# A change to a kernel

A Trainium2 kernel in Tile. Each change is traced through the code before it is run; then its result is given, and at the end why.

## The inputs

From the reference program:

~~~python
D_MODEL = 1024
BATCH = 1
SEQ = 2048
DEPTH = 2
N_A_LAYERS = DEPTH // 2
N_B_LAYERS = DEPTH - N_A_LAYERS
SSM_EXPAND = 2
D_INNER = SSM_EXPAND * D_MODEL
SSM_HEAD_DIM = 64
SSM_HEADS = D_INNER // SSM_HEAD_DIM
SSM_GROUPS = 4
SSM_STATE = 128
CONV_WIDTH = 4
CHUNK = 256
CONV_DIM = D_INNER + 2 * SSM_GROUPS * SSM_STATE
SSM_IN_DIM = D_INNER + CONV_DIM + SSM_HEADS
MLA_HEADS = 16
QK_NOPE = 64
QK_ROPE = 32
V_HEAD = 64
Q_LORA = 384
KV_LORA = 256
ROPE_BASE = 10000.0
Q_BLOCK = 128
MLA_IN_DIM = Q_LORA + MLA_HEADS * V_HEAD
EPS = 1e-6
kernel_name = "yoco_mamba2_mla_hybrid"
~~~

The reference program's inputs, by name, type and shape:

~~~text
x: float32 [1, 2048, 1024]
positions: int32 [1, 2048]
g_pre: float32 [2, 1024]
ssm_w_in: float32 [1, 1024, 5152]
ssm_conv_w: float32 [1, 4, 3072]
ssm_conv_b: float32 [1, 3072]
ssm_dt_bias: float32 [1, 32]
ssm_A_log: float32 [1, 32]
ssm_D: float32 [1, 32]
ssm_g_out: float32 [1, 2048]
ssm_w_out: float32 [1, 2048, 1024]
kv_g_in: float32 [1024]
kv_w_down: float32 [1024, 288]
kv_g_latent: float32 [256]
kv_w_up: float32 [256, 2048]
mla_w_in: float32 [1, 1024, 1408]
mla_g_q: float32 [1, 384]
mla_w_uq: float32 [1, 384, 1536]
mla_w_out: float32 [1, 1024, 1024]
g_final: float32 [1024]
~~~

## The kernel

This version passes the check below. Parts that the changes do not touch are left out, as marked.

~~~python
import heapq
from collections import deque
from contextlib import ExitStack
import numpy as np
import concourse.bass as bass
import concourse.tile as tile
from concourse import mybir
from concourse._compat import with_exitstack
F32 = mybir.dt.float32
F32R = mybir.dt.float32r
BF16 = mybir.dt.bfloat16
F16 = mybir.dt.float16
# ... lines 13 to 18 left out
P = 128
T = 2048
D = 1024
DI = 2048
G = 4
H = 32
NH = 16
EPS = 1e-6
TB = 512
NB = T // TB
KD = D // P
# ... lines 30 to 34 left out
SZ = 4
EV0 = ['big', 'Xp', 'big', 'Sp', 'wsp']
EV1 = ['big', 'yT', 'Xp', 'big', 'Sp']
# ... lines 38 to 44 left out
RANKS = {
# ... lines 46 to 54 left out
    "E": "4820 7032 5941 11903 -484 5049 -1687 -1139 6364 6439 10885 -3760 3896 2631 1947 -2878 "
# ... lines 56 to 79 left out
    "D": "17214 3965 5505 -3742 ",
# ... lines 81 to 96 left out
PACKED = (("ident", P), ("triu", P), ("mask", P), ("g0", KD), ("go", 16), ("cw", 96), ("cb", 24),
          ("g1", KD), ("gk", KD), ("gkl", 2), ("gqs", 3), ("inv", 1),
          ("dtb", H), ("ea", H), ("Dsk", H))
PACK = sum(n for _, n in PACKED)
C1, C2, C3 = 6.28125, 1.93500518798828125e-3, 3.01991598196e-7
class Pace:
# ... lines 103 to 107 left out
        self.slot, self.order, self.coming, self.sums = {}, [], [], []
# ... lines 109 to 133 left out
    def issue(self, e, task, busy, delay=0.0, after=None):
# ... lines 135 to 137 left out
        if after:
            self.at(self.until[e] + delay, after, *task[1:])
# ... lines 140 to 143 left out
    def run(self):
        while True:
# ... lines 146 to 153 left out
            while self.coming and self.coming[0][0] <= self.now:
                _, _, f, args = heapq.heappop(self.coming)
# ... lines 156 to 158 left out
    def fits(self, task):
        kind, n, *at = task
        if kind == "E":
# ... lines 162 to 178 left out
    def tensor(self):
        if self.sums and self.spare["ps"]:
            return self.do_Y(self.sums.pop())
# ... lines 182 to 192 left out
    def do_S(self, n, j, c):
# ... lines 194 to 196 left out
        if j == c == 0:
            self.ready["SP"].append(("D", n))
        self.issue("PE", ("S", n, j, c), 3 * (w / 2.4 + 2.5) + 60 * (c == qb), 200,
                   lambda *t: self.ready["DVE"].append(("M", *t)))
    def do_D(self, n):
        self.issue("SP", ("D", n), (1200, 1200, 1800, 600)[self.jobs[n][1]])
# ... lines 203 to 208 left out
    def do_N(self, n, j):
        qb = self.jobs[n][1]
        self.issue("DVE", ("N", n, j), 250 if qb else 70, 120,
                   lambda n, j: self.ready["ACT"].extend(("E", n, j, c) for c in range(qb + 1)))
    def do_E(self, n, j, c):
        self.take("Pr", n, j, c)
        self.issue("ACT", ("E", n, j, c), 245 + self.width(n, j, c) * 0.832, 175, self.scored_out)
# ... lines 216 to 221 left out
        at = n if n >= 4 * NH - 4 else n // 4 * 4 + 3
# ... lines 223 to 326 left out
class Net:
# ... lines 328 to 331 left out
    def name(self, s):
        self.n += 1
        return f"{s}_{self.n}"
    def t(self, pool, tag, shape, dt=F32, bufs=None):
        return pool.tile(shape, dt, name=self.name(tag), tag=tag, bufs=bufs)
# ... lines 337 to 359 left out
    def split(self, hi, lo, src, scale=None):
        nc = self.nc
        if scale is None:
            nc.scalar.activation(hi, src, AF.Copy)
            nc.vector.tensor_tensor(lo, src, hi.bitcast(F32), ALU.subtract)
        else:
            nc.scalar.activation(hi, src, AF.Copy, scale=scale)
            nc.vector.scalar_tensor_tensor(lo, src, scale, hi.bitcast(F32), ALU.mult, ALU.subtract)
    def pair16(self, hi, lo, src, scale=1.0):
        self.nc.scalar.activation(hi, src, AF.Copy, scale=scale)
        self.nc.vector.scalar_tensor_tensor(lo, src, scale, hi, ALU.mult, ALU.subtract)
    def wunit(self, src, n, scale=None, norm=None):
        with self.tc.high_priority(AHEAD):
# ... lines 373 to 376 left out
            if norm is not None:
                self.nc.scalar.activation(w[1][:, :n], raw[:, :n], AF.Square,
                                          scale=1.0 if scale is None else scale, accum_out=norm)
            self.split(w[0][:, :n], w[1][:, :n], raw[:, :n], scale)
# ... lines 381 to 441 left out
    def dt_norm(self):
        nc, v = self.nc, self.nc.vector
        raw = self.t(self.wp, "wraw", [P, TB], bufs=WRAW)
        self.load_dt(raw)
        q = self.t(self.sp, "cacc", [P, TB], bufs=2)
        v.tensor_tensor(q[:, :KD * H], raw[:, :KD * H], raw[:, :KD * H], ALU.mult)
        v.tensor_reduce(self.nrm[:, :, 3 * G:3 * G + 1], q[:, :KD * H].rearrange("p (k c) -> p k c", k=KD),
                        AX.X, ALU.add)
    def load_dt(self, raw):
        self.nc.sync.dma_start(raw[:, :KD * H].rearrange("p (k c) -> p k c", k=KD),
# ... lines 452 to 495 left out
    def keep2(self, ks):
        nc, v, a = self.nc, self.nc.vector, self.a
        held = []
        for k in ks:
            rows = slice(k * P, (k + 1) * P)
            A, B = (self.t(self.hh, "hx", [P, D], bufs=4) for _ in range(2))
# ... lines 502 to 507 left out
            junk = self.t(self.wp, "wraw", [P, D], BF16, bufs=WRAW)
            for i, (x, g) in enumerate(((A, g1), (B[:, 0:384], g1), (B[:, 384:672], gk))):
                nc.scalar.activation(junk[:, :x.shape[1]], x, AF.Square, scale=g, accum_out=n[:, i:i + 1])
            f = self.row_power(n, 3, self.e2[:, k:k + 1], (g1, gk))
            wide = junk[:, 512:768].rearrange("p (j h i) -> p j h i", j=2, h=8)
            for j in range(2):
                x = junk[:, 256 + 16 * j:272 + 16 * j]
                v.tensor_copy(wide[:, j], x.unsqueeze(1).to_broadcast([P, 8, 16]))
            yield
            self.col_norms(junk[:, 512:768], 2, self.nkr, k == 0)
            for x, g, at in ((B[:, 384:672], 2, KV2), (B[:, 0:384], 1, CQ2),
# ... lines 519 to 523 left out
                if len(held) > 1:
                    nc.sync.dma_start(*held.pop(0))
                yield
        nc.sync.dma_start(*held.pop(0))
# ... lines 528 to 556 left out
    def channel_powers(self):
# ... lines 558 to 567 left out
        v.tensor_copy(row, r.unsqueeze(1).to_broadcast([1, 8, 16]))
# ... lines 569 to 589 left out
    def keep_up(self):
        nc, v, a = self.nc, self.nc.vector, self.a
        held = []
        for k in range(5):
            key = k < 2
            src, r0, gain, n0 = (a["kv_w_up"], k, self.gkl, 0) if key else (a["mla_w_uq"], k - 2, self.gqs, 4)
            rows, g = slice(r0 * P, (r0 + 1) * P), gain[:, r0:r0 + 1]
            A = self.t(self.hh, "hx", [P, D], bufs=4)
            nc.sync.dma_start(A, src[rows, 0:D])
            parts = [A]
            if not key:
                B = self.t(self.hh, "hx", [P, D], bufs=4)
                nc.sync.dma_start(B[:, 0:TB], src[rows, D:D + TB])
# ... lines 603 to 605 left out
            squares = [self.t(self.wp, "wraw", [P, D], BF16, bufs=WRAW)[:, :x.shape[1]] for x in parts]
            for i, x in enumerate(parts):
                nc.scalar.activation(squares[i], x, AF.Square, scale=g, accum_out=n[:, i:i + 1])
# ... lines 609 to 613 left out
            for i in range(2 if key else 3):
# ... lines 615 to 617 left out
                if len(held) > 1:
                    nc.sync.dma_start(*held.pop(0))
                yield
        nc.sync.dma_start(*held.pop(0))
# ... lines 622 to 627 left out
    def beside(parts, more):
        for main in parts:
            for _ in main:
                next(more, None)
                yield
        for _ in more:
            pass
    def w2(self, at, n, k, late=False):
# ... lines 636 to 648 left out
    def dt_pair(self, b):
        nc = self.nc
        w = self.t(self.wp, "wraw", [P, KD, 2, H], F16, bufs=WRAW)
        if b == 1:
            raw = self.t(self.wp, "wraw", [P, TB], bufs=WRAW)
            self.load_dt(raw)
            for k in range(KD):
                self.pair16(w[:, k, 0], w[:, k, 1], raw[:, k * H:(k + 1) * H], self.rw[:, k:k + 1])
# ... lines 657 to 660 left out
    def rsqrt(self, pool, ms, n):
# ... lines 662 to 668 left out
        for _ in range(3):
# ... lines 670 to 677 left out
    def rows_rms(self, tiles, junk, width):
        nc = self.nc
        ms = self.t(self.sm, "ms", [P, 4])
        for i, (x, j) in enumerate(zip(tiles, junk)):
            nc.scalar.activation(j, x, AF.Square, scale=float(width) ** -0.5,
                                 accum_out=ms[:, i:i + 1])
        return self.rsqrt(self.sm, ms[:, :len(tiles)], len(tiles))
    def transposed(self, tiles, k, tag="tr"):
        ps = self.t(self.pp, tag, [P, TB], bufs=4)
        for i, x in enumerate(tiles):
            self.nc.tensor.transpose(ps[:, i * P:(i + 1) * P], x[:, k * P:(k + 1) * P], self.ident)
        return ps
    def constants(self, cp):
        nc, a = self.nc, self.a
        self.pack = cp.tile([P, PACK], F32, name="pack")
        self.idb = cp.tile([P, P], BF16, name="idb")
        self.un2, self.unh2 = cp.tile([P, 1], F32, name="un2"), cp.tile([P, 1], F32, name="unh2")
        self.mk = cp.tile([P, P], BF16, name="mk")
        at = 0
        for name, n in PACKED:
            setattr(self, name, self.pack[:, at:at + n])
            at += n
    def layer_constants(self, cp):
        nc, a = self.nc, self.a
        nc.sync.dma_start(self.pack, a["c_pack"])
        wdt = self.t(self.wp, "wraw", [P, TB], bufs=WRAW)
        nc.sync.dma_start(wdt[:, :KD * H].rearrange("p (k c) -> p k c", k=KD),
                          a["ssm_w_in"][:, DI + 3072:].rearrange("(k p) c -> p k c", p=P))
        self.ones_r = cp.tile([P, P], F32R, name="ones")
        self.ones = self.ones_r.bitcast(F32)
        nc.vector.memset(self.ones, 1.0)
        self.halo = cp.tile([P, 24, 3], F32, name="halo")
        nc.vector.memset(self.halo, 0.0)
        self.halfpi = cp.tile([P, 1], F32, name="halfpi")
        nc.vector.memset(self.halfpi, TWO_PI / 4)
        self.wdt = self.t(self.wp, "wsp", [P, KD, 2, H], F32R, bufs=WSP)
        self.nrm = cp.tile([P, KD, 3 * G + 1], F32, name="nrm")
        self.rw = cp.tile([P, KD], F32, name="rw")
        self.nrmw = cp.tile([P, 32], F32, name="nrmw")
        self.gw = cp.tile([P, 16], F32, name="gw")
        self.unw = cp.tile([P, 1], F32, name="unw")
        self.xg = cp.tile([P, KD], F32, name="xg")
        self.e2 = cp.tile([P, KD], I32, name="e2")
        self.xg2 = cp.tile([P, KD], F32, name="xg2")
        self.e3 = cp.tile([P, 5], I32, name="e3")
        self.xg3 = cp.tile([P, 5], F32, name="xg3")
        self.unk, self.unq = cp.tile([P, 1], F32, name="unk"), cp.tile([P, 1], F32, name="unq")
        self.one16 = cp.tile([P, 1], BF16, name="one16")
        nc.vector.memset(self.one16, 1.0)
        qk = cp.tile([P, 41], F32, name="qk")
        self.nk, self.nq, self.nkr, self.ksc, self.qsc = (
            qk[:, i:i + n] for i, n in ((0, 9), (9, 12), (21, 2), (23, 9), (32, 9)))
        self.gkv = cp.tile([P, 2], F32, name="gkv")
        nc.vector.tensor_scalar(self.gkv, self.gkl, 16.0, None, ALU.mult)
        self.un = cp.tile([P, 1], F32, name="un")
        self.unh = cp.tile([P, 1], F32, name="unh")
        self.split(self.wdt[:, :, 0], self.wdt[:, :, 1], wdt[:, :KD * H].rearrange("p (k c) -> p k c", k=KD))
        nc.vector.tensor_scalar(self.cw, self.cw, 0.5, None, ALU.mult)
        nc.vector.tensor_scalar(self.cb, self.cb, 0.5, None, ALU.mult)
        nc.vector.tensor_scalar(self.gqs, self.gqs, 96.0 ** -0.5, None, ALU.mult)
        nc.scalar.activation(self.ea, self.ea, AF.Exp)
        nc.vector.tensor_copy(self.idb, self.ident)
        nc.vector.tensor_copy(self.mk, self.mask)
    def layers(self):
        with ExitStack() as ctx:
            tc = self.tc
            early = ExitStack()
            self.hh = early.enter_context(tc.tile_pool(name="hh", bufs=8, side="right"))
            self.wp = ctx.enter_context(tc.tile_pool(name="wp", bufs=4))
            self.sp = ctx.enter_context(tc.tile_pool(name="sp", bufs=2))
            cp = ctx.enter_context(tc.tile_pool(name="fc", bufs=1))
            self.fd = ctx.enter_context(tc.tile_pool(name="fd", bufs=2, space=DRAM))
            self.mamba(cp)
            self.mla(early)
# ... lines 752 to 758 stand in the diff
        for part in (self.prep(0, self.g0), self.steps(0), self.xbc(0, 0), self.zgate(0, 0)):
            for _ in part:
                pass
        for n, (b, g) in enumerate(items):
            parts, total = [], 0
            if n:
                parts.append(self.outp(*items[n - 1]))
                total += 8
            if n + 1 < len(items):
                parts += [self.xbc(*items[n + 1]), self.zgate(*items[n + 1])]
                if n > G:
                    parts[0:2] = parts[1::-1]
                elif n == G:
                    parts.insert(2, self.out_power())
                total += 24
            else:
                parts.append(self.mla_gate(0, 0))
                total += 8
            if g == G - 2 and b + 1 < NB:
                self.load_x(b + 1, self.a["x"][(b + 1) * TB:(b + 2) * TB])
                if b == 0:
                    parts = parts[1:] + parts[:1] + [self.row_scale()]
                parts += [self.prep16(b + 1, self.xg), self.steps(b + 1)]
                total += 3
            elif b == 0 and g == 1:
                self.dt_norm()
            elif g == G - 2:
                self.load_x(NB, self.h_d[0:TB])
                parts.append(self.prep16(NB, self.xg2))
                total += 2
            elif g == 0 and b == NB - 1:
                parts = [self.beside(parts, self.value_scale())]
            elif g == 1 and b == NB - 1:
                parts = [self.beside(parts, self.keep_up())]
            elif b == NB - 2:
                parts = [self.beside(parts, self.keep2({0: (0, 1, 2), 1: (3, 4, 5), 3: (6, 7)}[g]))]
            scan, done, step = self.ssd(b, g, items[n + 1] if n + 1 < len(items) else None), 0, 0
            for part in parts:
                for _ in part:
                    step += 1
                    while done * total < 20 * step and done < 20:
                        next(scan, None)
                        done += 1
            for _ in scan:
                pass
        self.tail = self.outp(*items[-1])
    def value_scale(self):
        nc, v = self.nc, self.nc.vector
        raw = [self.t(self.hh, "hx", [P, D], bufs=4) for _ in range(2)]
        mag = [self.t(self.hh, "hx", [P, D], F32R, bufs=4) for _ in range(2)]
        for k in range(2):
            nc.sync.dma_start(raw[k], self.a["kv_w_up"][k * P:(k + 1) * P, 1024:])
        yield
        for k in range(2):
            nc.scalar.activation(mag[k], raw[k], AF.Abs, scale=self.gkl[:, k:k + 1])
            yield
        for n in range(2):
            cs = slice(n * 512, (n + 1) * 512)
            ps = self.t(self.pp, "tr", [P, TB], bufs=4)
            for k in range(2):
                nc.tensor.matmul(ps, self.ones_r, mag[k][:, cs], start=k == 0, stop=k == 1)
            x = self.t(self.wp, "wraw", [P, TB], bufs=WRAW)
            v.tensor_scalar(x, ps, TINY, None, ALU.max)
            yield
            e, f = x.bitcast(I32), self.t(self.wp, "wraw", [P, TB], I32, bufs=WRAW)
            v.tensor_scalar(e, e, 23, None, ALU.logical_shift_right)
            v.tensor_scalar(f, e, -1, 264, ALU.mult, ALU.add)
            yield
            v.tensor_scalar(f, f, 23, None, ALU.logical_shift_left)
            v.tensor_scalar(e, e, -25, None, ALU.add)
            yield
            v.tensor_scalar(e, e, 23, None, ALU.logical_shift_left)
# ... lines 831 to 839 left out
    def load_x(self, b, src, tag="hx"):
        nc = self.nc
        self.xn[b] = xs = [self.t(self.hh, tag, [P, D], bufs=4) for _ in range(4)]
        for i in range(4):
            nc.sync.dma_start(xs[i], src[i * P:(i + 1) * P, :])
        r = self.rows_rms(xs, [self.t(self.sp, "yt", [P, D], BF16, bufs=2) for _ in xs], D)
        parts = 4 if b == 0 else 1
        for c in range(parts):
            for i, x in enumerate(xs):
                v = x[:, c * D // parts:(c + 1) * D // parts]
                if parts > 1 and i == 3:
                    nc.scalar.activation(v, v, AF.Copy, scale=r[:, i:i + 1])
                else:
                    nc.vector.tensor_scalar(v, v, r[:, i:i + 1], None, ALU.mult)
    def prep(self, b, gain):
        xs = self.xn.pop(b)
        self.xT[b] = []
        for k in range(KD):
            ps = self.transposed(xs, k)
            u = self.t(self.xq, "xT", [P, 2, TB], F32R, bufs=8)
            self.split(u[:, 0, :], u[:, 1, :], ps, gain[:, k:k + 1])
            self.xT[b].append(u)
            if k % 4 == 3:
                yield
    def prep16(self, b, factors, tag="tr", each=4):
        xs = self.xn.pop(b)
        self.xT[b] = []
        for k in range(KD):
            ps = self.transposed(xs, k, tag)
            if k % 2 == 0:
                u = self.t(self.xq, "xT", [P, 2, 2, TB], F16, bufs=8)
            w = u[:, k % 2]
            self.pair16(w[:, 0, :], w[:, 1, :], ps, factors[:, k:k + 1])
            self.xT[b].append(w)
            if k % each == each - 1:
                yield
    def xbc(self, b, g):
        nc, w_in, xT = self.nc, self.a["ssm_w_in"], self.xT[b]
        outs = []
        for chans, tag, bufs in (([16 + g, 20 + g], "BC", 4), ([4 * g + j for j in range(4)], "xs", 8)):
            banks = [self.t(self.pp, "mm", [P, TB], bufs=4) for _ in chans]
            def load(k, raw):
                rows = slice(k * P, (k + 1) * P)
# ... lines 883 to 897 left out
                    nc.scalar.activation(w[1], raw[:, :n], AF.Square, accum_out=self.nrm[:, k, at:at + 1])
                    self.split(*w, raw[:, :n])
                return w
            def product(bank, k, i, w, start, stop):
                s = slice(i * P, (i + 1) * P)
                self.mm3(bank, w[0][:, s], w[1][:, s], xT[k][:, 0, :], xT[k][:, 1, :], start, stop)
            def evacuate(bank, i):
                ch = chans[i]
                raw = self.t(self.sp, "craw", [P, TB + 3], bufs=3)
                nc.gpsimd.tensor_copy(raw[:, 0:3], self.halo[:, ch, :])
                nc.scalar.activation(raw[:, 3:], bank, AF.Copy, scale=self.un if b else 1.0)
                nc.gpsimd.tensor_copy(self.halo[:, ch, :], raw[:, TB:TB + 3])
                acc = self.t(self.sp, "cacc", [P, TB], bufs=2)
                wk = [self.cw[:, 4 * ch + k:4 * ch + k + 1] for k in range(4)]
                nc.scalar.activation(acc, raw[:, 0:TB], AF.Identity, scale=wk[0], bias=self.cb[:, ch:ch + 1])
                for k in range(1, 4):
                    nc.vector.scalar_tensor_tensor(acc, raw[:, k:k + TB], wk[k], acc, ALU.mult, ALU.add)
                o = self.t(self.sp, tag, [P, TB], bufs=bufs)
                nc.scalar.activation(o, acc, AF.Tanh)
                nc.vector.scalar_tensor_tensor(o, o, 1.0, acc, ALU.add, ALU.mult)
                outs.append(o)
            yield from self.sweep(KD, banks, weights, product, evacuate)
        self.conv[b, g] = outs
    def zgate(self, b, g):
        nc, xT = self.nc, self.xT[b]
        banks, out = [self.t(self.pp, "mm", [P, TB], bufs=4) for _ in range(4)], []
        def load(k, raw):
            nc.sync.dma_start(raw, self.a["ssm_w_in"][k * P:(k + 1) * P, g * 512:(g + 1) * 512])
        def weights(k):
            if b:
                return self.wpair(b, g, 0, 512, k, load)
            return self.wunit(self.a["ssm_w_in"][k * P:(k + 1) * P, g * 512:(g + 1) * 512], 512,
                              norm=self.nrm[:, k, 3 * g:3 * g + 1])
        def product(bank, k, i, w, start, stop):
            s = slice(i * P, (i + 1) * P)
            self.mm3(bank, xT[k][:, 0, s], xT[k][:, 1, s], *w, start, stop)
        def evacuate(bank, i):
            sz = self.t(self.sp, "sz", [P, TB], bufs=SZ)
            nc.scalar.activation(sz, bank, AF.Tanh, scale=self.unh if b else 0.5)
            nc.vector.scalar_tensor_tensor(sz, sz, 1.0, bank, ALU.add, ALU.mult)
            out.append(sz)
        yield from self.sweep(KD, banks, weights, product, evacuate)
        self.sz[b, g] = out
    def outp(self, b, g):
        nc, a, t0 = self.nc, self.a, b * TB
        if g == 0:
            self.hs[b] = [self.t(self.hh, "hs", [P, D], bufs=4) for _ in range(4)]
            for i in range(4):
                nc.sync.dma_start(self.hs[b][i], a["x"][t0 + i * P:t0 + (i + 1) * P, :])
        hs, yT, rr = self.hs[b], self.yT.pop((b, g)), self.rr.pop((b, g))
        for n in range(2):
            banks = [self.t(self.pp, "mm", [P, TB], bufs=4) for _ in range(4)]
            def weights(j):
                if b:
                    return self.opair(b, g, n, j)
                r0, at = g * 512 + j * P, 4 * g + j
                return self.wunit(a["ssm_w_out"][r0:r0 + P, n * 512:(n + 1) * 512], 512,
                                  self.go[:, at:at + 1], self.nrmw[:, 2 * at + n:2 * at + n + 1])
            def product(bank, j, i, w, start, stop):
                self.mm3(bank, yT[i][:, 0, j, :], yT[i][:, 1, j, :], *w, start, stop)
            def evacuate(bank, i):
                hv = hs[i][:, n * 512:(n + 1) * 512]
                nc.vector.scalar_tensor_tensor(hv, bank, rr[:, i:i + 1], hv, ALU.mult, ALU.add)
            yield from self.sweep(4, banks, weights, product, evacuate)
        if g == G - 1:
            for i in range(4):
                nc.sync.dma_start(self.h_d[t0 + i * P:t0 + (i + 1) * P, :], hs[i])
    def steps(self, b):
        nc, v, xT = self.nc, self.nc.vector, self.xT[b]
        ps = self.t(self.pp, "tr", [P, TB], bufs=4)
        w = self.dt_pair(b) if b else self.wdt
        for k in range(KD):
# ... lines 970 to 976 stand in the diff
        for c in range(4):
# ... lines 978 to 984 stand in the diff
            return x.unsqueeze(1).to_broadcast([P, 4, H])
        def v4(x):
            return x.rearrange("p (c h) -> p c h", c=4)
        v.tensor_tensor(v4(raw), both[:, :, 0], b4(self.dtb), ALU.add)
        v.tensor_tensor(v4(raw), both[:, :, 1], v4(raw), ALU.add)
        v.scalar_tensor_tensor(e, raw, -1.0, raw, ALU.mult, ALU.max)
        nc.scalar.activation(e, e, AF.Exp, scale=-1.0)
        v.tensor_scalar(q, e, 2.0, None, ALU.add)
        v.reciprocal(q, q)
        v.tensor_tensor(e, e, q, ALU.mult)
        v.tensor_tensor(q, e, e, ALU.mult)
        v.tensor_scalar(p, q, 2.0 / 17, 2.0 / 15, ALU.mult, ALU.add)
        for n in (13, 11, 9, 7, 5, 3, 1):
            v.tensor_tensor(p, p, q, ALU.mult)
            v.tensor_scalar(p, p, 2.0 / n, None, ALU.add)
        v.tensor_tensor(p, p, e, ALU.mult)
        dt = tmp("d_dt")
        v.scalar_tensor_tensor(dt, raw, 0.0, p, ALU.max, ALU.add)
        v.tensor_tensor(v4(dA), v4(dt), b4(self.ea), ALU.mult)
        ps = self.t(self.pp, "tr", [P, TB], bufs=4)
        nc.tensor.matmul(ps[:, 0:P], self.triu, dA, start=True, stop=True)
        nc.tensor.matmul(ps[:, P:2 * P], self.ones, dA, start=True, stop=True)
        nc.tensor.matmul(ps[:, 2 * P:3 * P], dA, self.triu, start=True, stop=True)
        ncum, ecum, dec, wend = tmp("d_cum"), tmp("d_ecum"), tmp("d_dec"), tmp("d_wend")
        nc.scalar.activation(ncum, ps[:, 0:P], AF.Copy, scale=-1.0)
        nc.scalar.activation(ecum, ncum, AF.Exp)
# ... lines 1011 to 1017 stand in the diff
        self.dtv[b] = dt, ncum, ecum, dec, wend, d
        yield
    def pair(self, tag, n, bufs):
        return self.t(self.sp, tag, [P, 2, n], F32R, bufs=bufs)
    def halves(self, u, x):
# ... lines 1023 to 1036 stand in the diff
        Bt, Ct = self.pair("Bt", P, 2), None
        self.split(Bt[:, 0], Bt[:, 1], pb[:, 0:P])
        if b + c:
            Ct = self.halves(self.pair("Ct", P, 2), CT[:, s])
        CB = self.t(self.sp, "CB", [P, P], bufs=2)
        nc.vector.tensor_tensor(CB, pb[:, P:2 * P], self.triu, ALU.mult)
        for h in range(8):
            act(E[:, h, :], E[:, h, :], AF.Relu, bias=ncum[:, h0 + h:h0 + h + 1])
        act(E, E, AF.Exp, scale=-1.0)
        nc.gpsimd.tensor_tensor(E, E, CB.unsqueeze(1).to_broadcast([P, 8, P]), ALU.mult)
        self.scan[b, g, c] = [E, Bt, Ct]
    def inputs(self, b, g, c):
        nc, v, act = self.nc, self.nc.vector, self.nc.scalar.activation
        dt, ncum, ecum, dec, wend, cumT = self.dtv[b]
        xs = self.conv[b, g][2:]
        s, h0 = slice(c * P, (c + 1) * P), c * H + g * 8
        def v8(x):
            return x.rearrange("p (h d) -> p h d", h=8)
        px = self.t(self.pp, "tr", [P, TB], bufs=4)
        for j in range(4):
            nc.tensor.transpose(px[:, j * P:(j + 1) * P], xs[j][:, s], self.ident)
        Xd, Xw = self.t(self.sp, "Xd", [P, TB], bufs=2), self.t(self.sp, "Xw", [P, TB], bufs=1)
        with self.tc.high_priority(20):
            v.tensor_tensor(v8(Xd), v8(px), dt[:, h0:h0 + 8].unsqueeze(2).to_broadcast([P, 8, 64]), ALU.mult)
# ... lines 1061 to 1069 stand in the diff
        nc, v, act = self.nc, self.nc.vector, self.nc.scalar.activation
        dt, ncum, ecum, dec, wend, cumT = self.dtv[b]
        ms, e2 = self.t(self.sm, "ms", [P, 4]), self.t(self.sm, "e2y", [P, 4], I32)
        self.yT[b, g] = []
# ... lines 1074 to 1079 stand in the diff
        if b:
            old = self.halves(self.pair("Sp", TB, 1), self.state[g])
        for c in range(4):
            h0 = c * H + g * 8
            later = (b, g, c + 1) if c < 3 else after and (*after, 0)
            def heads(x):
                return x[:, h0:h0 + 8].unsqueeze(2).to_broadcast([P, 8, 64])
            first = b == 0 and c == 0
            last = b == NB - 1 and c == 3
            if later:
                self.decays(*later)
            yield
            E, Bt, Ct, Xd, y, Xp = self.scan.pop((b, g, c))
            yi = self.t(self.pp, "tr", [P, TB], bufs=4)
            for h in range(8):
                hc = slice(h * 64, (h + 1) * 64)
# ... lines 1096 to 1108 stand in the diff
                if first:
                    st = self.state[g] = self.t(self.sp, f"st{g}", [P, TB], bufs=1)
                    v.tensor_copy(st, pst)
                else:
                    st = self.state[g]
                    nc.gpsimd.tensor_tensor(v8(st), v8(st), heads(dec), ALU.mult)
                    v.tensor_tensor(st, st, pst, ALU.add)
                if c < 3:
                    old = self.halves(self.pair("Sp", TB, 1), st)
            yield
            if later:
                self.inputs(*later)
            yield
            if b:
                v.scalar_tensor_tensor(y, y, self.un, szs[c], ALU.mult, ALU.mult)
            else:
                v.tensor_tensor(y, y, szs[c], ALU.mult)
            u = self.t(self.sp, "yt", [P, 2, TB], F16, bufs=2) if b else None
            junk = u[:, 1].bitcast(BF16) if b else self.t(self.sp, "yt", [P, TB], bufs=2)
            act(junk, y, AF.Square, scale=0.5 * 512.0 ** -0.5, accum_out=ms[:, c:c + 1])
            if b:
                v.tensor_scalar(e2[:, c:c + 1], ms[:, c:c + 1].bitcast(I32), 24, None, ALU.logical_shift_right)
                s = self.t(self.sm, "ys", [P, 1], I32)
                v.tensor_scalar(s, e2[:, c:c + 1], -1, 198, ALU.mult, ALU.add)
                v.tensor_scalar(s, s, 23, None, ALU.logical_shift_left)
                self.pair16(u[:, 0], u[:, 1], y, s.bitcast(F32))
                if c % 2 == 0:
                    two = self.t(self.sp, "yT", [P, 2, 8, P], F16, bufs=4)
                nc.sync.dma_start(two[:, c % 2], u.rearrange("p s c -> p (s c)"), transpose=True)
                self.yT[b, g].append(two[:, c % 2].rearrange("p (s j) t -> p s j t", s=2))
                yield
                continue
            ps = self.t(self.pp, "tr", [P, TB], bufs=4)
            for j in range(4):
                nc.tensor.transpose(ps[:, j * P:(j + 1) * P], y[:, j * P:(j + 1) * P], self.ident)
            u = self.t(self.sp, "yT", [P, 2, 4, P], F32R, bufs=4)
            self.split(u[:, 0], u[:, 1], ps.rearrange("p (j t) -> p j t", j=4))
            self.yT[b, g].append(u)
            yield
        r = self.rsqrt(self.sm, ms, 4)
        rr = self.t(self.sm, "rr", [P, 4])
        if b:
            v.tensor_scalar(e2, e2, 56, None, ALU.add)
            v.tensor_scalar(e2, e2, 23, None, ALU.logical_shift_left)
            v.scalar_tensor_tensor(rr, r, self.unw, e2.bitcast(F32), ALU.mult, ALU.mult)
        else:
            v.tensor_scalar(rr, r, 0.5, None, ALU.mult)
        self.rr[b, g] = rr
        del self.conv[b, g]
    def ev(self, dt=F16):
        self.evs = self.evs[1:] + self.evs[:1]
        tag = self.evs[0]
        if tag == "wsp":
            return self.t(self.wp, tag, [P, 2, TB], dt, bufs=WSP)
        bufs = {"big": 2, "yT": 4}.get(tag, 1)
        return self.t(self.sp, tag, [P, 2, TB], dt, bufs=bufs)
    def mla(self, early):
        def go(part, n=99):
            for _ in range(n):
                if next(part, self) is self:
                    break
        for b in range(NB):
            last = b == NB - 1
            if not last:
                self.load_x(NB + b + 1, self.h_d[(b + 1) * TB:(b + 2) * TB], "hs" if b == 1 else "hx")
            tables = self.rope_tables(b)
            self.evs = EV0 if b == 0 else EV1
            kv = self.mla_kv_down(b, tables)
            go(kv, 1)
            cq = self.mla_cq(b)
            go(cq, 1)
            go(kv)
            self.qT = []
# ... lines 1182 to 1192 left out
            after = iter(()) if last else self.prep16(NB + b + 1, self.xg2, "mm", 1)
            for n in range(8):
                go(main, 1)
                go(up, 1)
                if not last:
                    go(after, 1)
# ... lines 1199 to 1202 left out
            go(after)
            self.xT.pop(NB + b)
# ... lines 1205 to 1207 left out
    def rope_tables(self, b):
        nc, v = self.nc, self.nc.vector
        pi = self.t(self.sp, "yt", [P, TB], I32, bufs=2)
        nc.sync.dma_start(pi, self.a["positions"][b * TB:(b + 1) * TB].partition_broadcast(P))
        ang = self.t(self.sp, "sz", [P, TB], bufs=4)
# ... lines 1213 to 1220 left out
        cos = self.t(self.sp, "sz", [P, TB], bufs=4)
        v.scalar_tensor_tensor(cos, ang, -1.0, ang, ALU.mult, ALU.max)
        nc.scalar.activation(cos, cos, AF.Sin, scale=-1.0, bias=self.halfpi)
        nc.scalar.activation(ang, ang, AF.Sin)
        return cos, ang
    def rope(self, p1, p2, cos, sin, d1, d2, n, t0, scale):
        nc, v = self.nc, self.nc.vector
        for pa, fa, pb, fb, op, d in ((p1, cos, p2, sin, ALU.subtract, d1), (p1, sin, p2, cos, ALU.add, d2)):
            x = self.t(self.sp, "cacc", [P, TB], bufs=2)
            y = self.t(self.sp, "craw", [P, TB], bufs=3)
# ... lines 1231 to 1234 left out
            self.pair16(u[:n, 0, :], u[:n, 1, :], x[:n], scale[:n])
            nc.gpsimd.dma_start(d[:, :, t0:t0 + TB], u[:n])
    def token_gemm(self, xT, w, width, tag):
        banks = [self.t(self.pp, tag, [P, TB], bufs=4) for _ in range(4)]
        for k in range(KD):
            u = w(k)
            for i in range(4):
                s = slice(i * P, (i + 1) * P)
                self.mm3(banks[i][:, :width], xT[k][:, 0, s], xT[k][:, 1, s],
                         u[0][:, :width], u[1][:, :width], k == 0, k == KD - 1)
        return banks
    def latent(self, banks, width, total):
        nc = self.nc
        raw = [self.t(self.sp, "xs", [P, TB], bufs=8) for _ in range(4)]
        for i in range(4):
            nc.scalar.activation(raw[i][:, :total], banks[i][:, :total], AF.Copy, scale=self.un2)
        nrm = [x[:, :width] for x in raw]
        r = self.rows_rms(nrm, [self.t(self.sp, "yt", [P, D], BF16, bufs=2)[:, :width] for _ in raw], width)
# ... lines 1253 to 1255 left out
    def turned(self, nrm, factors, place):
        out = [[] for _ in factors]
# ... lines 1258 to 1264 left out
    def mla_kv_down(self, b, tables):
        nc = self.nc
        banks = self.token_gemm(self.xT[NB + b], lambda k: self.w2(KV2, 288, k), 288, "mm")
        nrm, raw = self.latent(banks, 256, 288)
        yield
        self.cT, self.cV = self.turned(nrm, (self.xg3[:, 0:2], 2048.0),
# ... lines 1271 to 1279 left out
    def mla_cq(self, b):
        banks = self.token_gemm(self.xT[NB + b], lambda k: self.w2(CQ2, 384, k), 384, "tr")
        nrm, _ = self.latent(banks, 384, 384)
        yield
        self.qT += self.turned(nrm, (self.xg3[:, 2:5],),
                               lambda: self.t(self.sp, "yT", [P, 2, TB], F16, bufs=4))[0]
    def mla_gate(self, b, n):
        nc, v, xT, t0 = self.nc, self.nc.vector, self.xT[NB + b], b * TB
        banks = [self.t(self.pp, "mm" if n == 0 else "tr", [P, TB], bufs=4) for _ in range(4)]
        def weights(k):
            return self.w2(GA2 + n * 1024, 512, k, b + n > 0)
        def product(bank, k, i, w, start, stop):
            s = slice(i * P, (i + 1) * P)
            self.mm3(bank, w[0][:, s], w[1][:, s], xT[k][:, 0, :], xT[k][:, 1, :], start, stop)
        def evacuate(bank, i):
            sz = self.t(self.sp, "xs", [P, TB], bufs=8)
            nc.scalar.activation(sz, bank, AF.Tanh, scale=self.unh2)
            v.scalar_tensor_tensor(sz, sz, 1.0, bank, ALU.add, ALU.mult)
            r0 = n * 512 + i * P
            (nc.sync if b == NB - 1 else nc.gpsimd).dma_start(self.gate_d[r0:r0 + P, t0:t0 + TB], sz)
        yield from self.sweep(KD, banks, weights, product, evacuate)
    def mla_up(self, b, tables):
        nc, cT, cV, t0 = self.nc, self.cT, self.cV, b * TB
        def bank(tag):
            return self.t(self.pp, tag, [P, TB], bufs=4)
        def chan(xT, u, i, tag):
            ps, s = bank(tag), slice(i * P, (i + 1) * P)
            for k, x in enumerate(xT):
                self.mm3(ps, u[k][:, 0, s], u[k][:, 1, s], x[:, 0], x[:, 1], k == 0, k == len(xT) - 1)
            return ps
        def out(ps, d, scale):
            u = self.ev()
            self.pair16(u[:, 0, :], u[:, 1, :], ps, scale)
# ... lines 1313 to 1326 left out
        while ahead:
            (n, w), ahead = ahead, next(todo, None)
            qT = self.qT
            for i in range(2 if n == 6 else 4):
                at = n % 2 * 4 + i
                r0 = at * P
                if n < 2:
                    out(chan(cT, w, i, "tr"), self.kn_d[r0:r0 + P], self.ksc[:, at:at + 1])
                elif n < 4:
                    ps, s = bank("tr"), slice(i * P, (i + 1) * P)
# ... lines 1337 to 1342 left out
                    h0 = 8 * (n - 2)
                    nc.gpsimd.dma_start(self.v_d[h0:h0 + 8, :, 4 * b + i].rearrange("h p d -> p h d"),
# ... lines 1345 to 1351 left out
    def open_heads(self):
# ... lines 1353 to 1355 left out
        self.K = [self.t(self.hp, "K", [P, 4, T], F16, bufs=2) for _ in range(2)]
# ... lines 1357 to 1366 left out
    def load_k(self, h, lo, hi, q=None):
        q, ts = q or self.nc.gpsimd, slice(lo * TB, hi * TB)
        K = self.keys[h] = self.K[h % 2][0:96, 0:2]
        q.dma_start(K[0:64, :, ts], self.kn_d[h * 64:(h + 1) * 64, :, ts])
    def load_kr(self, lo, hi):
        ts = slice(lo * TB, hi * TB)
        for K in self.K:
            self.nc.gpsimd.dma_start(K[64:96, 0:2, ts], self.kr_d[:, :, :, ts].rearrange("r q s t -> (r q) s t"))
    def held(self, i):
        while len(self.X) <= i:
            self.X.append(self.t(self.xq, "xT", [P, 4, TB], F16, bufs=8))
# ... lines 1378 to 1382 left out
    def load_q(self, h, n, q=None):
        q, ts = q or self.nc.gpsimd, slice(n * TB, (n + 2) * TB)
# ... lines 1385 to 1389 left out
    def place_lows(self, sp, n):
# ... lines 1391 to 1393 left out
        return out + [self.t(sp, "PL", [P, TB], F16, bufs=n - 12) for _ in range(n - 12)]
    def load_wo(self, k):
        raw = self.t(self.wo, "wr", [P, 2, TB], bufs=4)
        self.nc.sync.dma_start(raw.rearrange("p n c -> p (n c)"), self.a["mla_w_out"][k * P:(k + 1) * P, :])
        self.wraw.append(raw)
    def split_wo(self, k):
# ... lines 1400 to 1405 left out
        self.nc.scalar.activation(hi, self.wraw[k], AF.Copy)
# ... lines 1407 to 1409 left out
    def load_gated(self, b, k, o, gt, rb):
        ts, rows = slice(b * TB, (b + 1) * TB), slice(k * P, (k + 1) * P)
        self.nc.sync.dma_start(o, self.o_d[rows, ts])
        self.nc.sync.dma_start(gt, self.gate_d[rows, ts])
        for j in range(2):
            self.nc.sync.dma_start(rb[j * 64:(j + 1) * 64], self.ri_d[2 * k + j, ts].partition_broadcast(64))
# ... lines 1416 to 1419 left out
    def attention(self):
        with ExitStack() as ctx:
# ... lines 1422 to 1426 left out
            sp = ctx.enter_context(self.tc.tile_pool(name="asp", bufs=2, reuse_waits="tile"))
            with self.tc.manual_schedule():
                self.heads(sp)
    def heads(self, sp):
# ... lines 1431 to 1434 left out
        jobs, slot = pace.jobs, pace.slot
        sums, outs, left = {}, {}, {}
        psum = [self.t(self.pp, tag, [P, TB], bufs=4) for tag in ("mm", "tr") for _ in range(4)]
        made = {name: [self.t(sp, name, shape, dt, bufs=BUFS[name]) for _ in range(BUFS[name])] for name, shape, dt in (
            ("Pr", [P, TB], F32), ("HL", [P, 2, TB], F16), ("PX", [P, 8, TB], F16), ("PH", [P, TB], F16))}
        made["PL"] = self.place_lows(sp, BUFS["PL"])
        ring = [self.t(sp, "mx", [P, 6], bufs=8) for _ in range(8)]
        for m in ring:
            v.memset(m[:, 5:6], PSHIFT)
        moves = [self.t(sp, "nm", [P, 1], bufs=8) for _ in range(8)]
# ... lines 1445 to 1448 left out
        def S(n, j, c):
# ... lines 1450 to 1456 left out
            qs, ks = slice(j * P, (j + 1) * P), slice(c * TB, c * TB + w)
# ... lines 1458 to 1463 left out
        def D(n):
# ... lines 1465 to 1486 left out
        def E(n, j, c):
# ... lines 1488 to 1502 left out
        def A(n, k):
            c = slice(pace.first(n, k) * P, TB)
            nc.scalar.activation(tile("PH", n, k)[:, c], bank("T", n, k)[:, c], AF.Copy)
        def B(n, k):
            c = slice(pace.first(n, k) * P, TB)
# ... lines 1508 to 1524 left out
        def V(n, k):
            both = not pace.paired(n, k)
            w = vals[jobs[n][0]][:, k, :]
            product(n, k, slice(0, P), w, 0)
            if both:
                product(n, k, slice(0, P), w, 1)
        def W(n, g):
            for i, k in enumerate(LOWS[jobs[n][1]][g]):
                half_rows = slice(64 * (i % 2), 64 * (i % 2) + 64)
                product(n, k, half_rows, vals[jobs[n][0]][:, k, 0:64], 1)
        def F(n):
            u = outs[n] = self.t(sp, "Os", [64, TB], bufs=2)
            nc.scalar.activation(u, bank("O", n)[64:128, :], AF.Copy)
        def C(n):
            v.tensor_tensor(outs[n], bank("O", n)[0:64, :], outs[n], ALU.add)
        def R(n):
            h, qb = jobs[n]
            rows = slice(4 * qb if h == NH - 1 else 0, 4 * qb + 4)
# ... lines 1543 to 1548 left out
        def Z(n):
# ... lines 1550 to 1552 left out
            nc.scalar.activation(r, bank("Y", n)[:m, 0:P], AF.Copy, scale=0.5 * PSCALE)
            end = (4 * qb + 4) * P
            nc.sync.dma_start(self.ri_d[h, end - m * P:end].rearrange("(j q) -> j q", q=P), r)
        def O(n):
            h, qb = jobs[n]
            nc.sync.dma_start(self.o_d[h * 64:(h + 1) * 64, qb * TB:(qb + 1) * TB], outs.pop(n))
        steps = dict(S=S, M=M, N=N, E=E, D=D, C=C, L=L, X=X, T=T, A=A, B=B, V=V, W=W, F=F, O=O, R=R, Y=Y, Z=Z)
        end = max(i for i, task in enumerate(pace.order) if task[0] == "X")
        for i, (what, *where) in enumerate(pace.order):
            steps[what](*where)
            if i == end:
                for k in range(4):
                    self.split_wo(k)
                    if k < 2:
                        parts = early(k)
                        self.gate(k, *parts)
                        u = self.t(self.xq, "xT", [P, 2, TB], F32R, bufs=8)
                        self.split(u[:, 0], u[:, 1], parts[0])
                        self.oT.append((u[:, 0], u[:, 1]))
    def back(self):
        nc, a, v = self.nc, self.a, self.nc.vector
        with ExitStack() as ctx:
            sp = ctx.enter_context(self.tc.tile_pool(name="bsp", bufs=2, reuse_waits="tile"))
# ... lines 1576 to 1587 left out
            def products(ps, u, k, i, n):
                s = slice(i * P, (i + 1) * P)
# ... lines 1590 to 1593 left out
            def final(b, tiles, at):
                r = self.rows_rms(tiles, [self.t(sp, "junk", [P, D], BF16, bufs=2) for _ in tiles], D)
# ... lines 1596 to 1599 left out
            def rows(b):
                hs = [self.t(sp, "h", [P, D], bufs=5) for _ in range(4)]
                for i in range(4):
                    r0 = b * TB + i * P
                    nc.sync.dma_start(hs[i], self.h_d[r0:r0 + P, :])
                return hs
            banks = {(n, i): bank(n) for n in range(2) for i in range(4)}
            for k in range(KD):
# ... lines 1608 to 1613 left out
                if k == 2:
                    gf = sp.tile([P, D], F32, name="gf")
                    nc.sync.dma_start(gf, a["g_final"].partition_broadcast(P))
            hs = rows(0)
            for b in range(1, NB):
                oT = []
                for n in range(2):
                    for i in range(4):
                        residual(hs[i], banks[n, i], n)
# ... lines 1623 to 1625 left out
                final(b - 1, hs, 0)
                oT += [gated(b, k) for k in range(6, KD)]
                hs = rows(b)
# ... lines 1629 to 1635 left out
            for i, h in enumerate(hs):
                ms = self.t(sp, "ms", [P, 2], bufs=2)
                for n in range(2):
# ... lines 1639 to 1642 left out
                    nc.scalar.activation(self.t(sp, "junk", [P, D], BF16, bufs=2)[:, :512], hv, AF.Square,
                                         scale=float(D) ** -0.5, accum_out=ms[:, n:n + 1])
# ... lines 1645 to 1649 left out
                nc.scalar.activation(lo, lo, AF.Copy, scale=r)
# ... lines 1651 to 1653 left out
    def run(self):
        tc = self.tc
        with ExitStack() as whole:
            cp = whole.enter_context(tc.tile_pool(name="const", bufs=1))
            dp = whole.enter_context(tc.tile_pool(name="dram", bufs=1, space=DRAM))
            self.pp = whole.enter_context(tc.tile_pool(name="pp", bufs=4, space=PSUM))
            self.sm = whole.enter_context(tc.tile_pool(name="sm", bufs=4))
            self.constants(cp)
            self.h_d = dp.tile([T, D], F32, name="h_d")
            self.gate_d = dp.tile([D, T], F32, name="gate_d")
            self.o_d = dp.tile([D, T], F32, name="o_d")
# ... lines 1665 to 1671 left out
            self.wdt_d = dp.tile([P, KD * 2 * H], F16, name="wdt_d")
            self.wo_d = dp.tile([DI, 2, 2, TB], F16, name="wo_d")
            self.w16_d = dp.tile([D, G, 2560], F16, name="w16_d")
            self.w2_d = dp.tile([D, ALL2], F16, name="w2_d")
# ... lines 1676 to 1681 left out
def layout(x, positions, g_pre, ssm_w_in, ssm_conv_w, ssm_conv_b, ssm_dt_bias, ssm_A_log, ssm_D,
# ... lines 1683 to 1700 left out
    out = {
        "x": np.asarray(x)[0], "positions": np.asarray(positions)[0],
        "c_pack": np.concatenate([pack[k] for k, _ in PACKED], axis=1),
# ... lines 1704 to 1712 left out
def kernel(**inputs):
# ... lines 1714 to 1720 left out
    aps["out"] = nc.dram_tensor("out_0_dram", (T, D), F32, kind="ExternalOutput").ap()
# ... lines 1722 to 1724 left out
    return r.results[0]["out_0_dram"].reshape(1, T, D)
~~~

## The check

Each version is built for the chip and then run in the instruction-level simulator with its race detector on. The run must end, and the outputs must be finite and agree with the reference within bounds. A version can fail by a data race, a semaphore race, a deadlock, NaN or inf, wrong values, a read of memory that it has not written, or a refusal by the build. The simulator fills memory that was never written with NaN and refuses most reads of bytes that still belong to an earlier tile. Tile gives a tile its slot at its first write; tiles of one tag take their slots in the order in which the code first writes them, while other ready work may be reordered; a deadlock over slots is found when the kernel is built. The race detector takes semaphore waits and drains, with what follows from them, as order. Queue order serves between TensorE's matmuls and transposes, except in the row-tile case below; on another engine it does not order a compute instruction's write after an earlier compute instruction's read, whatever the distance. It also counts as data races, when nothing orders them, two engines on one PSUM bank and 32-partition quadrant, reads included; two matmuls from different row tiles of one tiling mode into one bank and quadrant; and two Pool instructions in which different Q7 cores both read or both write the same 16 partitions, the cores being counted from each operand's start partition. A wait on an engine's compute instruction covers its earlier compute instructions. Most reads of SBUF or PSUM bytes last written under another tensor's name are refused, padding included.

## Change 1, to the kernel above

~~~diff
--- before.py
+++ after.py
@@ -752,7 +752,7 @@
     def mamba(self, cp):
         nc = self.nc
         self.state = [None] * G
-        self.xn, self.xT, self.dtv, self.conv, self.sz, self.yT, self.rr, self.hs, self.scan = {}, {}, {}, {}, {}, {}, {}, {}, {}
+        self.xn, self.xT, self.dtv, self.conv, self.sz, self.yT, self.rr, self.hs, self.scan, self.fetched = ({} for _ in range(10))
         items = [(b, g) for b in range(NB) for g in range(G)]
         self.load_x(0, self.a["x"][0:TB])
         self.layer_constants(cp)
@@ -970,7 +970,7 @@
             for n in range(2):
                 nc.tensor.matmul(ps[0:2 * H, :], w[:, k].rearrange("p n h -> p (n h)"), xT[k][:, n, :],
                                  start=k + n == 0, stop=k + n == KD)
-        wk = self.t(self.sp, "big", [P, D], bufs=2)
+        wk = self.t(self.sp, "craw", [P, TB + 3], bufs=3)
         rt = self.t(self.sp, "yt", [2 * H, TB], bufs=2)
         nc.scalar.activation(rt, ps[0:2 * H, :], AF.Copy, scale=self.un[0:2 * H] if b else 1.0)
         ps = self.t(self.pp, "tr", [P, TB], bufs=4)
@@ -978,7 +978,8 @@
             nc.tensor.transpose(ps[:, c * 2 * H:(c + 1) * 2 * H], rt[:, c * P:(c + 1) * P],
                                 self.ident[0:2 * H, 0:2 * H])
         both = ps[:, 0:8 * H].rearrange("p (c n h) -> p c n h", c=4, n=2)
-        raw, e, q, p, dA, cT = (wk[:, n * P:n * P + P] for n in range(6))
+        raw, e, q, p = (wk[:, n * P:n * P + P] for n in range(4))
+        dA, cT = e, q
         def tmp(tag):
             return self.t(self.sp, tag, [P, P])
         def b4(x):
@@ -1011,7 +1012,6 @@
         nc.scalar.activation(dec, ps[:, P:2 * P], AF.Exp, scale=-1.0)
         v.tensor_tensor(wend, ps[:, P:2 * P], ncum, ALU.add)
         nc.scalar.activation(wend, wend, AF.Exp, scale=-1.0)
-        v.tensor_tensor(wend, wend, dt, ALU.mult)
         v.tensor_copy(cT, ps[:, 2 * P:3 * P])
         d = self.fd.tile([P, P], F32, name=self.name("cumT"), tag="cumT")
         nc.sync.dma_start(d, cT)
@@ -1023,14 +1023,17 @@
         self.nc.scalar.activation(u[:, 0], x, AF.Copy)
         self.nc.gpsimd.tensor_tensor(u[:, 1], x, u[:, 0].bitcast(F32), ALU.subtract)
         return u
+    def fetch(self, b, g, c):
+        E = self.fetched[b, g, c] = self.t(self.sp, "big", [P, D], bufs=2).rearrange("p (h t) -> p h t", h=8)
+        h0, cumT = c * H + g * 8, self.dtv[b][5]
+        self.nc.sync.dma_start(E.rearrange("p h t -> p (h t)"),
+                               cumT[h0:h0 + 8, :].rearrange("h t -> (h t)").partition_broadcast(P))
     def decays(self, b, g, c):
         nc, act = self.nc, self.nc.scalar.activation
         dt, ncum, ecum, dec, wend, cumT = self.dtv[b]
         BT, CT = self.conv[b, g][0:2]
         s, h0 = slice(c * P, (c + 1) * P), c * H + g * 8
-        E = self.t(self.sp, "big", [P, D], bufs=2).rearrange("p (h t) -> p h t", h=8)
-        nc.sync.dma_start(E.rearrange("p h t -> p (h t)"),
-                          cumT[h0:h0 + 8, :].rearrange("h t -> (h t)").partition_broadcast(P))
+        E = self.fetched.pop((b, g, c))
         pb = self.t(self.pp, "tr", [P, TB], bufs=4)
         nc.tensor.transpose(pb[:, 0:P], BT[:, s], self.ident)
         nc.tensor.matmul(pb[:, P:2 * P], BT[:, s], CT[:, s], start=True, stop=True)
@@ -1061,9 +1064,7 @@
         y = self.t(self.sp, "y", [P, TB], bufs=2)
         skip = self.Dsk[:, g * 8:g * 8 + 8].unsqueeze(2).to_broadcast([P, 8, 64])
         v.tensor_tensor(v8(y), v8(px), skip, ALU.mult)
-        for h in range(8):
-            hc = slice(h * 64, (h + 1) * 64)
-            act(Xw[:, hc], px[:, hc], AF.Copy, scale=wend[:, h0 + h:h0 + h + 1])
+        nc.gpsimd.tensor_tensor(v8(Xw), v8(Xd), wend[:, h0:h0 + 8].unsqueeze(2).to_broadcast([P, 8, 64]), ALU.mult)
         Xp = self.halves(self.pair("Xp", TB, 1), Xw)
         self.scan[b, g, c] += [Xd, y, Xp]
     def ssd(self, b, g, after):
@@ -1074,6 +1075,8 @@
         def v8(x):
             return x.rearrange("p (h d) -> p h d", h=8)
         if b + g == 0:
+            self.fetch(0, 0, 0)
+            self.fetch(0, 0, 1)
             self.decays(0, 0, 0)
             self.inputs(0, 0, 0)
         szs = self.sz.pop((b, g))
@@ -1096,13 +1099,15 @@
                 for t in (slice(0, 64), slice(64, P)):
                     nc.tensor.matmul(yi[t, hc], E[:, h, t], Xd[:, hc], start=True, stop=True)
             v.tensor_tensor(y, y, yi, ALU.add)
+            if c < 2 or after:
+                self.fetch(*((b, g, c + 2) if c < 2 else (*after, c - 2)))
             yield
             if not first:
                 pi = self.t(self.pp, "tr", [P, TB], bufs=4)
                 self.late3(pi, Ct[:, 0], Ct[:, 1], old[:, 0], old[:, 1])
                 t = self.t(self.sp, "yt", [P, TB], bufs=2)
                 v.tensor_tensor(v8(t), v8(pi), heads(ecum), ALU.mult)
-                nc.gpsimd.tensor_tensor(y, y, t, ALU.add)
+                v.tensor_tensor(y, y, t, ALU.add)
             if not last:
                 pst = self.t(self.pp, "tr", [P, TB], bufs=4)
                 self.late3(pst, Bt[:, 0], Bt[:, 1], Xp[:, 0], Xp[:, 1])
~~~

### Trace

1. The diff, hunk by hunk.
- `mamba`: adds the dict `self.fetched`.
- `steps`, `wk`: moves from tag "big" `[P, D]` bufs=2 to tag "craw" `[P, TB + 3]` bufs=3.
- `steps`, views: four 128-column views of `wk`; `dA` shares `e`, `cT` shares `q`.
- `steps`: drops `wend *= dt`.
- New `fetch`: makes the "big" tile `E` and its broadcast DMA from `cumT`; `decays` pops it from `self.fetched`.
- `inputs`: eight ScalarE copies from PSUM `px` become one GpSimd `tensor_tensor`, `Xw = Xd * wend`.
- `ssd` start: `fetch(0, 0, 0)` and `fetch(0, 0, 1)`.
- `ssd` loop: a `fetch` two chunks ahead, after `y += yi`.
- `ssd`: `y += t` moves from GpSimd to VectorE.

2. Ten names receive `range(10)` dicts: xn, xT, dtv, conv, sz, yT, rr, hs, scan, fetched. The count matches.

3. Views of `wk`. The highest column is 3·128+128 = 512, inside 515. Is `e` dead when `dA` overwrites it? Its last read is `v.tensor_tensor(p, p, e, ALU.mult)`, which precedes `v.tensor_tensor(v4(dA), ...)`. Is `q` dead when `cT` overwrites it? Its last read is in the `for n in (13, ..., 1)` loop, before `v.tensor_copy(cT, ...)`. The three matmuls read `dA` (columns 128–255) while `cT` takes 256–383. Columns 512–514 are neither written nor read. Tile tracks the write-after-read edges inside one tile.

4. Slots of "craw". `steps` has one `yield`, at its end, so the whole life of `wk` is traced unbroken. The earlier "craw" tiles come from `evacuate` in `xbc`, and each one's readers are traced inside that call. No earlier holder needs anything behind `wk`. Later `xbc` tiles need only the DMA `dma_start(d, cT)` to finish.

5. Arithmetic. Before: `Xw = px * (wend * dt)`. After: `Xd = px * dt` and `Xw = Xd * wend`, with the same columns `h0:h0 + 8` for both factors. The product is equal up to rounding. No other printed line reads the finished `wend`. `Xd`, `wend` and `Xw` are SBUF tiles of pool `sp`, so the rule in the Trainium skill, "PSUM — Partial Sum Buffer", that GpSimd cannot reach PSUM is kept. All three start at partition 0 with 128 partitions, so each Q7 core stays on its own 16. The next GpSimd reader, in `halves`, reads `Xw` on those partitions, as a tracked read. The removed copies were `px`'s only ScalarE readers; two VectorE readers remain.

6. Keys of `self.fetched`. Item (0,0): c=0 and c=1 are fetched at the start, `decays(0,0,0)` pops the first. At c=0, `decays(later)` pops chunk 1 and `fetch` makes chunk 2. At c=1: pops 2, makes 3. At c=2: pops 3, makes `(*after, 0)`. At c=3: pops `(*after, 0)`, makes `(*after, 1)`. For the last item (3,3), `after` is None, so `c < 2 or after` stops fetching at c=2, and `later` is None at c=3. Every pop has its entry.

7. Slots of "big", bufs=2. At chunk c the code order is: matmuls read E(c), then `fetch` writes E(c+2). E(c+1) holds the other slot. E(c+2) needs E(c)'s slot, whose readers are all traced before the fetch. With `wk` gone from the tag, no third tile competes inside `mamba`; `ev()` uses "big" only in `mla`, after the last scan. No cycle follows from the printed lines.

8. Does `self.dtv[b]` exist when `fetch` crosses into the next block? `fetch(b+1, 0, 0)` is traced in item (b, 3) at c=2. `steps(b + 1)` is a part of item (b, 2), under `g == G - 2`, and all parts of that item run to the end before item (b, 3) starts. So `d` is written by `dma_start(d, cT)` one item earlier. `steps(b+1)` makes a new "cumT" tile `d`, while block b's stays live in `self.dtv[b]`. Rows reach `h0 + 8` = 3·32+24+8 = 128 at most.

9. `decays(*after, 0)` still runs at c=3, so its need for `self.conv[after]` is at the same scan step as before. The added lines contain no `yield`; the count stays 5 per chunk, 20 per item, matching `done < 20`.

10. Can the earlier fetch block the sync queue in a cycle? The DMA of E(c+2) waits for the `yi` matmuls of chunk c. Those need E(c), `Xd` and a "tr" bank, all produced by work traced earlier. Weight loads behind it on the queue feed `mm3` matmuls traced later than the fetch. At the very start, `fetch(0,0,0)` and `fetch(0,0,1)` take two unused slots. At item (3,2), `load_x(NB, ...)` and `prep16` use "hx", "yt", "tr" and "xT", none holding "big". The `heads` schedule under `manual_schedule` is untouched.

11. A changed release time: "Xw" has bufs=1 and "Xp" bufs=1. In `inputs(later)`, `Xw` is written once the previous `halves` has read the old one, traced a chunk earlier. `Xp` needs `late3(pst, ...)` of chunk c, traced before the `yield` that precedes `self.inputs(*later)`. `Xd` (bufs=2) gains a GpSimd reader within the same call. Each release comes from earlier code.

12. `v.tensor_tensor(y, y, t, ALU.add)`: both inputs are SBUF from partition 0, so the quadrant hang described in the Trainium skill, "VectorE: DVE Perf Modes", does not apply. It reads `t` straight after VectorE wrote it; that page warns that a same-engine read-after-write needs a semaphore, and Tile records that edge from the access history of `t`. The body of `late3` is left out; its operands are unchanged.

13. Space. "craw" keeps 515 columns, "big" keeps `[P, D]`; no pool grows. E(c+2) is fully written by its DMA (8·128 = 1024 columns) before `decays` reads it, under its own name.

14. Weighing. No printed line gives a fault. The riskiest new access is the fetch two chunks ahead into a two-slot tag; it is closed by its place after the `yi` matmuls and by `wk` leaving "big". Second is the reuse of `e` and `q`, closed by their last reads in step 3. A slot deadlock from scheduler reordering remains possible but is not shown. The forecast is a pass.

Verdict before the run: it passes the check (chance of passing: 85 in 100).

### Result

The version passed the check. It also gave the right result on a Trainium2 chip.

## Why change 1 passed

A near version deadlocked:

~~~text
DeadlockException: Deadlock detected!
Tile hs_1188_6289 (needed by I-6293, InstDMACopy from kernel.py::946) is waiting for a slot of tag 'hs' of pool 'hh' (bufs=4); all of that tag's slots are held by hs_307_1669, hs_308_1670, hs_309_1671, hs_310_1672.
Tile Ct_832_4330 (needed by I-4331, InstActivation from kernel.py::1022) is waiting for a slot of tag 'Ct' of pool 'sp' (bufs=2); all of that tag's slots are held by Ct_754_3901, Ct_792_4126.
Tile big_719_3788 (needed by I-3796, InstTensorTensor from kernel.py::988) is waiting for a slot of tag 'big' of pool 'sp' (bufs=2); all of that tag's slots are held by big_630_3295, big_679_3566.
[cut]
~~~

From that version to this one:

~~~diff
--- before.py
+++ after.py
@@ -971,5 +971,5 @@
                 nc.tensor.matmul(ps[0:2 * H, :], w[:, k].rearrange("p n h -> p (n h)"), xT[k][:, n, :],
                                  start=k + n == 0, stop=k + n == KD)
-        wk = self.t(self.sp, "big", [P, D], bufs=2)
+        wk = self.t(self.sp, "craw", [P, TB + 3], bufs=3)
         rt = self.t(self.sp, "yt", [2 * H, TB], bufs=2)
         nc.scalar.activation(rt, ps[0:2 * H, :], AF.Copy, scale=self.un[0:2 * H] if b else 1.0)
@@ -979,5 +979,6 @@
                                 self.ident[0:2 * H, 0:2 * H])
         both = ps[:, 0:8 * H].rearrange("p (c n h) -> p c n h", c=4, n=2)
-        raw, e, q, p, dA, cT = (wk[:, n * P:n * P + P] for n in range(6))
+        raw, e, q, p = (wk[:, n * P:n * P + P] for n in range(4))
+        dA, cT = e, q
         def tmp(tag):
             return self.t(self.sp, tag, [P, P])
~~~

The place most likely to break is the two-slot tag "big". `fetch` now runs two chunks ahead, so inside the scan both slots are held: after the `yi` matmuls of chunk c, E(c+2) takes the slot of E(c) while E(c+1) holds the other. The rule comes from the code: a tag with bufs=2 serves two live tiles, first written in code order, so in straight code like this a third tile is safe on this tag when it finds a slot whose reads and writes all come earlier in the code, and deadlocks when the later ones in turn wait on it.

In the near version `wk` in `steps` was still that third tile. `steps(b + 1)` is traced in item (b, 2), after that item's 20 scan steps. The message shows `big_719_3788`, needed by an InstTensorTensor, waiting while `big_630_3295` and `big_679_3566` hold both slots; counting from the diff's line numbers, kernel.py::988 is the first write of `wk`, `v.tensor_tensor(v4(raw), both[:, :, 0], b4(self.dtb), ALU.add)`, behind two fetched `E` tiles. Their release needs scan work traced later; the cut message does not print the whole cycle. In the original kernel `decays` fetched only one chunk ahead, which left `wk` a slot freed by earlier code.

`wk = self.t(self.sp, "craw", [P, TB + 3], bufs=3)` removes the third claimant, and `dA, cT = e, q` fits the views into 512 of 515 columns. The build found that deadlock, so the near version gave no program.

The trace in hindsight. The forecast was right. Step 7 decided it: both "big" slots are held by fetched `E` tiles, each fetch follows the readers of the slot it takes, and "With `wk` gone from the tag, no third tile competes". The near version confirms that this line carries the case. Steps 3 and 4 closed the move to "craw". Steps 10 and 12 rested partly on left-out lines, the bodies of `sweep`, `mm3` and `late3`. The doubt in step 14 about a slot deadlock is settled by the successful build, and the rounding change of step 5 by the check and the chip run.

To carry over. When a prefetch is moved further ahead into a tag with few slots, count the live tiles of that tag at each point of the interleaved code, including scratch tiles from other functions that share the tag. In straight code, slots are safe when each new tile finds a slot whose reads and writes all stand earlier in the code.
